# A change to a kernel

A Trainium2 kernel in Tile. Each change is traced through the code before it is run; then its result is given, and at the end why.

## The inputs

From the reference program:

~~~python
D_MODEL = 1024
BATCH = 1
SEQ = 1024
DEPTH = 1
DEC_BATCH = 8
DEC_SEQ = 1
PAST_LEN = 8192
PAGE_SIZE = 128
D_MIX = D_MODEL
GROUP_W = D_MIX // 4
S5_CH = 16
S5_GROUPS = GROUP_W // S5_CH
S5_P = 64
SSD_HEADDIM = 64
SSD_HEADS = GROUP_W // SSD_HEADDIM
SSD_NGROUPS = 2
SSD_N = 64
SSD_CONV = 4
SSD_XBC = GROUP_W + 2 * SSD_NGROUPS * SSD_N
SSD_CHUNK = 64
HG_EXPAND = 64
HG_HEADS = GROUP_W // HG_EXPAND
HG_DV = GROUP_W // HG_HEADS
LB_FLOOR = 1e-30
GLA_HEADS = 4
GLA_DK = GROUP_W // 2 // GLA_HEADS
GLA_DV = GROUP_W // GLA_HEADS
GLA_RANK = 16
GLA_TAU = 16.0
VEC_CHUNK = 32
D_FF = 4 * D_MODEL
EPS = 1e-6
SPLITS = (GROUP_W,
          GROUP_W, SSD_XBC, SSD_HEADS,
          HG_HEADS * HG_EXPAND, HG_HEADS * HG_EXPAND, HG_HEADS * HG_DV, GROUP_W,
          GLA_HEADS * GLA_DK, GLA_HEADS * GLA_DK, GLA_HEADS * GLA_DV, GROUP_W, GLA_RANK)
N_IN = sum(SPLITS)
SPLIT_POINTS = tuple(int(v) for v in np.cumsum(SPLITS)[:-1])
_first_inputs = setup_inputs
~~~

The reference program's inputs, by name, type and shape:

~~~text
x_prompt: float32 [1, 1024, 1024]
x_sample: float32 [8, 1, 1024]
state_s5_re: float32 [1, 8, 16, 64]
state_s5_im: float32 [1, 8, 16, 64]
state_ssd_conv: float32 [1, 8, 3, 512]
state_ssd: float32 [1, 8, 4, 64, 64]
state_hgrn: float32 [1, 8, 4, 64, 64]
state_gla: float32 [1, 8, 4, 32, 64]
norm_mix_g: float32 [1, 1024]
w_in: float32 [1, 1024, 2836]
s5_lam_re: float32 [1, 16, 64]
s5_lam_im: float32 [1, 16, 64]
s5_log_dt: float32 [1, 16]
s5_b_re: float32 [1, 16, 64, 16]
s5_b_im: float32 [1, 16, 64, 16]
s5_c_re: float32 [1, 16, 16, 64]
s5_c_im: float32 [1, 16, 16, 64]
s5_d: float32 [1, 256]
s5_w_glu: float32 [1, 256, 256]
s5_b_glu: float32 [1, 256]
ssd_conv_w: float32 [1, 4, 512]
ssd_conv_b: float32 [1, 512]
ssd_dt_bias: float32 [1, 4]
ssd_a_log: float32 [1, 4]
ssd_d: float32 [1, 4]
ssd_norm_g: float32 [1, 256]
hg_lb_logits: float32 [1, 256]
hg_norm_g: float32 [1, 256]
gla_w_gk2: float32 [1, 16, 128]
gla_b_gk: float32 [1, 128]
gla_norm_g: float32 [1, 64]
w_out: float32 [1, 1024, 1024]
norm_mlp_g: float32 [1, 1024]
w_up: float32 [1, 1024, 4096]
w_down: float32 [1, 4096, 1024]
norm_final_g: float32 [1024]
~~~

## The kernel

This version passes the check below. Parts that the changes do not touch are left out, as marked.

~~~python
import math
from contextlib import ExitStack
import numpy as np
import concourse.bass as bass
import concourse.tile as tile
from concourse import mybir
F32 = mybir.dt.float32
F32R = mybir.dt.float32r
I32 = mybir.dt.int32
AF = mybir.ActivationFunctionType
OP = mybir.AluOpType
T = 1032
TP = 1024
NS = 8
HW = [512, 520]
H0 = [0, 512]
CK = [[(0, 512)], [(0, 260), (260, 520)]]
WM = 520
EPS = 1e-6
MAGIC = 12582912.0
IN_TILES = {
    'u0': 'u', 'u1': 'u',
    'z0': [(256, 384)], 'z1': [(384, 512)],
    'x0': [(512, 640)], 'x1': [(640, 768)], 'x2': [(768, 896)], 'x3': [(896, 1024)],
    'hq0': [(1028, 1156)], 'hq1': [(1156, 1284)],
    'hf0': [(1284, 1412)], 'hf1': [(1412, 1540)],
    'hi0': [(1540, 1668)], 'hi1': [(1668, 1796)],
    'hg0': [(1796, 1924)], 'hg1': [(1924, 2052)],
    'gq0': [(2052, 2180)], 'gk0': [(2180, 2308)],
    'gv0': [(2308, 2436)], 'gv1': [(2436, 2564)],
    'gg0': [(2564, 2692)], 'gg1': [(2692, 2820)],
    'dl': [(2820, 2836), 16, (1024, 1028), 92],
}
IN_ORDER = ['u0', 'u1', 'hi0', 'hi1', 'hf0', 'hf1', 'hq0', 'hq1', 'dl', 'gk0', 'gq0', 'gv0', 'gv1',
            'x0', 'x1', 'x2', 'x3', 'hg0', 'hg1', 'gg0', 'gg1', 'z0', 'z1']
S5_PERM = np.arange(256).reshape(8, 2, 16).transpose(1, 2, 0).reshape(256)
def _layout(items):
    d, o = {}, 0
    for n, w in items:
        d[n] = (o, w)
        o += w
    return d, o
PRM, NPRM = _layout([('g1', 8), ('g2', 8), ('gf', 8), ('cw', 16), ('cb', 4), ('dtb', 4), ('alog', 4),
                     ('dsk', 2), ('sng', 2), ('lbl', 2), ('hng', 2), ('bgk', 1), ('gng', 1), ('wgk', 128)])
PS5, NPS5 = _layout([('lre', 8), ('lim', 8), ('ldt', 8), ('bglu', 2), ('Bre', 128), ('Bim', 128), ('Cre', 128),
                     ('Cim', 128), ('sd', 128), ('dsel', 16), ('iota', 128), ('wglu', 512)])
CST, NCST = _layout([('ident', 128), ('tri', 128), ('mneg', 128), ('o1024', 128), ('bo64', 128), ('o256', 128),
# ... lines 48 to 50 left out
    def put(n, v):
        o, w = CST[n]
        c[:, o:o + w] = v
# ... lines 54 to 71 left out
class Prio:
    def __init__(self, tc, off):
        self.tc, self.off = tc, off
    def __enter__(self):
        self.tc.cur_priority += self.off
    def __exit__(self, *a):
        self.tc.cur_priority -= self.off
def width(ap):
    return int(np.prod(ap.shape[1:]))
class Kern:
    def __init__(self, tc, ctx, I, O):
        self.tc, self.nc, self.ctx, self.I, self.O = tc, tc.nc, ctx, I, O
        self.uid = 0
        self.pe = self.lat = self.dlat = 0.0
    def first(self):
        return Prio(self.tc, -1000000)
    def n(self, s):
        self.uid += 1
        return f"{s}_{self.uid}"
    def b(self, shape, name='t'):
        pool, tag, nb = self.here[:3]
        return pool.tile([128] + list(shape), F32, tag='b' + tag, name=self.n(name), bufs=nb)
    def q8(self, shape, name='t'):
        pool, tag = self.here[:2]
        return pool.tile([128] + list(shape), F32, tag='q' + tag, name=self.n(name), bufs=2)
    def sm(self, shape, tag, dt=F32, bufs=1):
        return self.smp.tile([128] + list(shape), dt, tag=tag, name=self.n(tag), bufs=bufs)
    def px(self, name='px'):
        tags = self.here[3]
        tags.append(tags.pop(0))
        return self.ps.tile([128, 512], F32, tag=tags[0], name=self.n(name), bufs=2)
    def pm(self, name='pm'):
        return self.ps.tile([128, 512], F32, tag='pm', name=self.n(name), bufs=4)
    def prm(self, n):
        o, w = PRM[n]
        return self.PR[:, o:o + w]
    def p5(self, n):
        o, w = PS5[n]
        return self.P5[:, o:o + w]
    def cst(self, n):
        o, w = CST[n]
        return self.CS[:, o:o + w]
    def act(self, out, in_, f=AF.Copy, **k):
        self.lat += 250 + width(out) / 1.2
        return self.nc.scalar.activation(out, in_, f, **k)
    def dve(self, out):
        self.lat += 90 + width(out) / 0.96
    def tt(self, out, a, b_, op=OP.mult):
        self.dve(out)
        return self.nc.vector.tensor_tensor(out, a, b_, op)
    def ts(self, out, a, s1, s2=None, op0=OP.mult, op1=None):
        self.dve(out)
        if s2 is None:
            return self.nc.vector.tensor_scalar(out, a, s1, None, op0=op0)
        return self.nc.vector.tensor_scalar(out, a, s1, s2, op0=op0, op1=op1)
    def stt(self, out, a, s, b_, op0, op1):
        self.dve(out)
        return self.nc.vector.scalar_tensor_tensor(out, a, s, b_, op0=op0, op1=op1)
    def cp(self, out, a):
        self.dve(out)
        return self.nc.vector.tensor_copy(out, a)
    def after(self, inst, other):
        self.tc.add_manual_dep(inst.ins, other.ins.name, mybir.DependencyInfo(mybir.DependencyClass.NoSync, mybir.DependencyReason.DATA),
                               reason='order')
    def mm(self, out, l, r, start=True, stop=True, token=None):
        n, m = width(r), width(l)
        if l.dtype == F32R:
            self.pe += n / 2.4
        elif m > 64:
            self.pe += 426 if n < 128 else 1.7 * n
        else:
            self.pe += max(80, 1.05 * n) if m > 32 else max(34, 0.58 * n)
        i = self.nc.tensor.matmul(out, l, r, start=start, stop=stop)
        if token:
            self.tc.stamp_issue_order_token(i.ins, token)
        return i
    def dma(self, out, in_):
        self.dlat = 3200
        return self.nc.sync.dma_start(out, in_)
    def tr(self, out, in_, k=128, base=0):
        self.pe += 109
        o = CST['ident'][0]
        return self.nc.tensor.transpose(out, in_, self.CS[base:base + k, o + base:o + base + k])
    def split(self, hi, lo, x):
        self.act(hi, x)
        self.tt(lo, x, hi.bitcast(F32), OP.subtract)
    def mixed(self, hf, k, x):
        w = HW[hf]
        if 'dbg' in self.O:
            self.dma(self.O['dbg'][k, :, H0[hf]:H0[hf] + w], x[:, :w])
        if self.M[hf] is None:
            self.dma(self.MX[hf][k], x[:, :w])
            self.stored[hf].append(k)
        else:
            self.mix_split(hf, k, x)
    def mix_split(self, hf, k, x):
        M, w = self.M[hf], HW[hf]
        self.split(M[:, k, :w], M[:, 8 + k, :w], x[:, :w])
    def mix_load(self, hf, ks):
        w = HW[hf]
        for k in ks:
            x = self.mp.tile([128, WM], F32, tag='b', name=self.n('mx'), bufs=13)
            self.dma(x[:, :w], self.MX[hf][k])
            self.mix_split(hf, k, x)
    def wprep(self, src, off=-1000000, parts=1, pool=None, pin=False):
        with Prio(self.tc, off):
            pool, nb = (pool, 4) if pool else (self.wp, 2)
            raw = pool.tile([128, 1024], F32, tag='raw', name=self.n('raw'), bufs=2)
            hi = pool.tile([128, 1024], F32R, tag='hi', name=self.n('hi'), bufs=nb)
            lo = pool.tile([128, 1024], F32R, tag='lo', name=self.n('lo'), bufs=nb)
            for c in range(0, 1024, 1024 // parts):
                c = slice(c, c + 1024 // parts)
                d = self.nc.sync.dma_start(raw[:, c], src[:, c])
                if pin:
                    self.tc.keep_in_program_order(d)
                self.split(hi[:, c], lo[:, c], raw[:, c])
        return hi, lo
    def mm3(self, hf, ps, whi, wlo, xhi, xlo, start, stop):
        for a, (w, x) in enumerate(((whi, xhi), (whi, xlo), (wlo, xhi))):
            for p, (c0, c1) in zip(ps, CK[hf]):
                self.mm(p[:, :c1 - c0], w, x[:, c0:c1], start=start and a == 0, stop=stop and a == 2)
    def rstd(self, out, ssq, newton=True):
        self.act(out, ssq, AF.Ln, bias=self.epsb)
        self.act(out, out, AF.Exp, scale=-0.5)
        if newton:
            n = out.shape[-1]
            t = self.sp.tile([128, 512], F32, tag='nw', name=self.n('nw'), bufs=1)[:, :n]
            self.tt(t, out, out)
            self.stt(t, ssq, EPS, t, OP.add, OP.mult)
            self.ts(t, t, -0.5, 1.5, OP.mult, OP.add)
            self.last = self.tt(out, out, t)
# ... lines 203 to 217 left out
    def drive(self, main, *strands):
        active = [[g, 0.0, None, [], here] for g, here in strands]
        main_ok, main_on, main_here = None, True, (None, None, None, ['px', 'py'])
        while main_on or active:
            can = main_on and (main_ok is None or main_ok())
            ready = [a for a in active if (a[2] is None or a[2]()) and not a[3]]
            a = min(ready, key=lambda a: a[1]) if ready else None
            if a and (a[1] <= self.pe or not can):
                self.pe = max(self.pe, a[1])
                self.lat = self.dlat = 0.0
                a[2], self.here = None, a[4]
                try:
                    r = next(a[0])
                except StopIteration:
                    active.remove(a)
                    for q in active:
                        if a in q[3]:
                            q[3].remove(a)
                            q[1] = max(q[1], self.pe + self.wait())
                    continue
                a[1] = self.pe + self.wait()
                if isinstance(r, list):
                    a[3] = [[g, a[1], None, [], a[4]] for g in r]
                    active += a[3]
                else:
                    a[2] = r
            else:
                assert can, "neither can go on"
                self.here = main_here
                try:
                    main_ok = next(main)
                except StopIteration:
                    main_on = False
    def wait(self):
        return self.lat * 1.5 + self.dlat + 400
    def need(self, hf, *names):
        return lambda: self.done[hf].issuperset(names)
    def setup(self):
        tc, nc, ctx = self.tc, self.nc, self.ctx
        pool = lambda n, **k: ctx.enter_context(tc.tile_pool(name=n, bufs=1, **k))
        self.cpool = pool("cp")
        self.wp = pool("wp")
        self.sp = pool("sp")
        self.hp = pool("hp")
        self.dp = pool("dp", space=bass.MemoryType.DRAM)
        self.ps = pool("ps", space=bass.MemoryType.PSUM)
        self.PR = self.cpool.tile([128, NPRM], F32, name='PR')
        self.CS = self.cpool.tile([128, NCST], F32, name='CS')
        self.MK = self.cpool.tile([128, 80], I32, name='MK')
        with Prio(tc, -4000000):
            nc.sync.dma_start(self.PR, self.I['prm'])
        self.epsb = self.cpool.tile([128, 1], F32, name='epsb')
        nc.vector.memset(self.epsb, EPS)
        self.PJ = [{n: self.dp.tile([64, 1024] if n in ('u0', 'u1') else [128, w], F32, name=f'pj{n}{h}') for n in IN_ORDER}
                   for h, w in enumerate(HW)]
        self.XD = [[self.dp.tile([128, w], F32, name=f'xd{h}{n}') for n in range(8)] for h, w in enumerate(HW)]
        self.MX = [[self.dp.tile([128, w], F32, name=f'mx{h}{n}') for n in range(8)] for h, w in enumerate(HW)]
        self.PJS = [self.dp.tile([128, NS], F32, name=f'pjs{s}') for s in range(2)]
        self.rpool = None
        self.steps = [None, None]
        self.stored = [[], []]
        self.X, self.M, self.done = [None, None], [None, None], [set(), set()]
    def slab(self, name):
        return self.hp.tile([128, 16, WM], F32R, tag='H', name=self.n(name), bufs=1)
    def right(self, name):
        if self.rpool is not None:
            self.rpool.close()
        self.rpool = ExitStack()
        return self.rpool.enter_context(self.tc.tile_pool(name=name, bufs=1, reuse_waits='tile', side='right'))
    def slab_right(self, name):
        return self.right(name).tile([128, 16, WM], F32R, name=name)
    def rows(self, name):
        return self.hp.tile([128, WM], F32, tag='R', name=self.n(name), bufs=2)
    def prep_x(self, hf):
        nc, w = self.nc, HW[hf]
        Hs = self.slab('xB') if hf else self.slab_right('xA')
        self.X[hf] = Hs
        for k in range(8):
            if hf:
                x, sq = (self.sp.tile([128, WM], F32, tag='io', name=self.n(n), bufs=4)[:, :w] for n in ('x', 'sq'))
            else:
                x, sq = (self.b([WM], n)[:, :w] for n in ('x', 'sq'))
            d = nc.sync.dma_start(x, self.I['xT'][k, :, H0[hf]:H0[hf] + w])
            if hf:
                self.tc.keep_in_program_order(d)
            else:
                if k in (0, 2, 4):
                    self.W0.append(self.wprep(self.I['w_in'][k // 2], 0, 1 if k else 2))
            g = self.prm('g1')[:, k:k + 1]
            self.act(Hs[:, k, :w], x, AF.Copy, scale=g)
            with Prio(self.tc, 0 if hf else 500000):
                self.act(sq, x, AF.Square)
            self.stt(Hs[:, 8 + k, :w], x, g, Hs[:, k, :w].bitcast(F32), OP.mult, OP.subtract)
            yield sq
    def sum_rows(self, hf, ps, x, start, stop):
        for p, (c0, c1) in zip(ps, CK[hf]):
            self.mm(p[:, :c1 - c0], self.cst('o1024'), x[:, c0:c1], start, stop)
    def row_factors(self, hf, ps):
        R = self.rows('R')
        for p, (c0, c1) in zip(ps, CK[hf]):
            self.rstd(R[:, c0:c1], p[:, :c1 - c0])
        return R
    def square_factors(self, hf, ssq):
        ps = [self.px() for _ in CK[hf]]
        self.sum_rows(hf, ps, ssq, True, True)
        with self.first():
            return self.row_factors(hf, ps)
    def product(self, hf, wt, Hs):
        hi, lo = wt
        ps = [self.pm() for _ in CK[hf]]
        w = HW[hf]
        for k in range(8):
            s = slice(k * 128, (k + 1) * 128)
            self.mm3(hf, ps, hi[:, s], lo[:, s], Hs[:, k, :w], Hs[:, 8 + k, :w], k == 0, k == 7)
            yield
        return [(p[:, :c1 - c0], c0, c1) for p, (c0, c1) in zip(ps, CK[hf])]
    def inproj(self, hf):
        Hs, pend = self.X[hf], []
        ssq = self.sp.tile([128, WM], F32, tag='ssq', name=self.n('ssq'), bufs=1) if hf == 0 else None
        pr = [self.ps.tile([128, 512], F32, tag='py', name='pr', bufs=2)] if hf == 0 else None
        for i, name in enumerate(IN_ORDER):
            if hf == 0 and 4 <= i < 12:
                with self.first():
                    sq = next(self.px1)
                    if i == 4:
                        self.cp(ssq, sq)
                    else:
                        self.tt(ssq, ssq, sq, OP.add)
            if hf == 0 and i == 16:
                ps = [self.pm() for _ in CK[1]]
                self.sum_rows(1, ps, ssq, True, True)
                with self.first():
                    self.R1 = self.row_factors(1, ps)
            wt = self.W0.pop(0) if self.W0 else self.wprep(self.I['w_in'][i])
            ps = yield from self.product(hf, wt, Hs)
            if i == 1 and hf == 0:
                for k in range(8):
                    self.sum_rows(hf, pr, self.sq0[k], k == 0, k == 7)
                with self.first():
                    self.R0 = self.row_factors(hf, pr)
                self.R0_ins = self.last
                self.done[0].add('R0')
            pend.append((name, ps))
            if hf or i >= 2:
                for a in pend:
                    with self.first():
                        self.spill(hf, self.R1 if hf else self.R0, *a)
                pend = []
    def spill(self, hf, R, name, ps):
        nc, w = self.nc, HW[hf]
        e = self.sp.tile([128, WM], F32, tag='io', name=self.n('ev'), bufs=4)
        if name in ('u0', 'u1'):
            for p, c0, c1 in ps:
                n1 = min(c1, 512)
                a, nn = c0 // 4, (n1 - c0) // 4
# ... lines 373 to 388 left out
        self.done[hf].add(name)
    def get(self, hf, name):
        t = self.b([WM], name)
        self.dma(t[:, :HW[hf]], self.PJ[hf][name])
        return t
    def s5_setup(self):
        nc, P = self.nc, self.p5
        s5 = self.s5p
        self.P5 = s5.tile([128, NPS5], F32, name='P5')
# ... lines 398 to 409 left out
        c1 = 6.28125
# ... lines 411 to 425 left out
        self.L = L = s5.tile([128, 2, 8, 5], F32, name='Lpow')
# ... lines 427 to 462 left out
        def cmul(ore, oim, a_re, a_im, b_re, b_im, t1, t2, neg_im=False):
            self.tt(t1, a_re, b_re)
            self.tt(t2, a_im, b_im)
            self.tt(ore, t1, t2, OP.subtract)
            self.tt(t1, a_re, b_im)
            self.tt(t2, a_im, b_re)
            if neg_im:
                self.stt(oim, t1, -1.0, t2, OP.mult, OP.subtract)
            else:
                self.tt(oim, t1, t2, OP.add)
# ... lines 473 to 476 left out
        W = self.q8([2, 8, 128], 'W')
        self.Q = s5.tile([128, 2, 8, 128], F32, name='Q')
# ... lines 479 to 512 left out
        self.sn, self.cs = s5.tile([128, 8, 128], F32, name='sn'), s5.tile([128, 8, 128], F32, name='cs')
# ... lines 514 to 518 left out
        self.m4 = s5.tile([128, 8], F32, name='m4')
        self.ts(a4, ar, 4.0)
        self.aexp(self.m4, a4, w)
        self.G = s5.tile([128, 2, 8, 128], F32, name='G')
# ... lines 523 to 539 left out
        Kd = self.dp.tile([2, 16, 8, 7, 16], F32, name='Kd')
        z = self.sm([2, 48], 's5z')
        nc.vector.memset(z, 0.0)
        self.nc.gpsimd.dma_start(bass.AP(tensor=Kd.tensor, offset=Kd.offset, ap=[[224, 128], [112, 2], [1, 48]]), z)
# ... lines 544 to 548 left out
        self.TT = s5.tile([128, 8, 128], F32, name='TT')
# ... lines 550 to 556 left out
        self.hc = s5.tile([128, 2, 8], F32, name='hc')
        self.hl = s5.tile([128, 2, 8], F32, name='hl')
        nc.vector.memset(self.hl, 0.0)
        nc.vector.memset(self.hc, 0.0)
    def s5(self, hf):
        nc = self.nc
        ns = 8 * hf
        N = 128 + ns
        yd = self.dp.tile([128, 8, N], F32, name=f'yd{hf}')
        yield self.need(hf, 'u0', 'u1')
        U = self.q8([8, 128 + 2 * ns], 'U')
# ... lines 568 to 576 left out
        Y = self.q8([8, N], 'Y')
# ... lines 578 to 691 left out
    def vtok(self, v):
        V = self.b([4, 128], 'V')
        p = self.px()
        for c in range(4):
            self.tr(p[:, c * 128:(c + 1) * 128], v[:, c * 128:(c + 1) * 128])
        self.act(V, p.rearrange("p (a b) -> p a b", a=4))
        return V
    def srows(self, vs):
        p = self.px()
        for i in range(2):
            self.tr(p[:8, i * 128:(i + 1) * 128], vs[i][:, 512:520])
        s = self.sm([256], 'srow')
        self.act(s[:8], p[:8, :256])
        return s
    def gated(self, hf, nm, q, k, f, vn, Tp, H, sel, state, o_state, p_state, mixi, gn, gates):
        nc = self.nc
        KD = 128 // H
        w = HW[hf]
        vs = [self.get(hf, n) for n in vn]
        S = self.smp.tile([128, Tp, 5, 64], F32, tag=nm + 'S', name=self.n('S'))
# ... lines 712 to 716 left out
        Q = self.q8([Tp, H, 512], 'Q')
        nc.gpsimd.memset(Q, 0.0)
        yield
        V = [self.vtok(v) for v in vs]
        if hf:
            sv = self.dp.tile([8, 256], F32, name=nm + 'sv')
            self.dma(sv, self.srows(vs)[:8])
        pr = []
# ... lines 725 to 737 left out
        D = self.b([16, 32], 'D')
        self.tt(D, self.cst('id32')[:, None, :].to_broadcast([128, 16, 32]), dg[:, :16, None].to_broadcast([128, 16, 32]))
        P = self.q8([16, 128], 'P')
        nc.gpsimd.memset(P, 0.0)
        F = [None] * Tp
        yield [self.levels(t, Tp, H, KD, Q, k[t], f[t], D, P, F) for t in range(Tp)]
        for b_ in range(4):
# ... lines 745 to 767 left out
        for ot in range(2):
# ... lines 769 to 781 left out
        if hf:
            po = self.px('pos')
            sts, qbs = [], []
            for t in range(Tp):
# ... lines 786 to 790 left out
                qb = self.smp.tile([128, H, 8], F32, tag=nm + 'qb', name=self.n('qb'), bufs=Tp)
                nc.vector.memset(qb, 0.0)
                bc = lambda x: x[t][:, 512:520, None].to_broadcast([128, 8, 64])
                self.tt(st, st, bc(f))
                self.tt(vb, vb, bc(k))
                self.tt(st, st, vb, OP.add)
                self.dma(o_state[:, t], st)
                for s in range(H):
                    r = slice(s * KD, s * KD + KD)
                    self.cp(qb[r, s], q[t][r, 512:520])
                sts.append(st)
                qbs.append(qb)
            yield
            for t in range(Tp):
                for s in range(H):
                    h = t * H + s
                    for b_ in range(8):
                        self.mm(po[64 * (h % 2):64 * (h % 2) + 64, (h // 2) * 8 + b_:(h // 2) * 8 + b_ + 1], sts[t][:, b_],
                                qbs[t][:, s, b_:b_ + 1])
            for ot in range(2):
                self.act(o[ot][:, 512:520], po[:, ot * 8:ot * 8 + 8])
        sq, rs = (self.q8([2, WM], n) for n in ('osq', 'ors'))
        for ot in range(2):
            self.act(sq[:, ot, :w], o[ot][:, :w], AF.Square)
        yield self.need(hf, *gates)
        for ot in range(2):
            for c0, c1 in CK[hf]:
                p = self.px()
                self.mm(p[:, :c1 - c0], self.cst('bo64'), sq[:, ot, c0:c1])
                self.act(rs[:, ot, c0:c1], p[:, :c1 - c0], AF.Ln, bias=self.epsb)
        self.act(rs[:, :, :w], rs[:, :, :w], AF.Exp, scale=-0.5)
        for ot in range(2):
            gt = self.get(hf, gates[ot])
            self.stt(gt[:, :w], o[ot][:, :w], gn[ot], gt[:, :w], OP.mult, OP.mult)
            self.tt(gt[:, :w], gt[:, :w], rs[:, ot, :w])
            self.mixed(hf, mixi + ot, gt)
    def levels(self, t, Tp, H, KD, Q, kt, ft, D, P, F):
# ... lines 828 to 830 left out
        at = slice(t * Hc, (t + 1) * Hc)
        for l in range(7):
# ... lines 833 to 869 left out
            nf = self.smp.tile([128, n2], F32, tag=f'F{l}', name=self.n('F'), bufs=2)
# ... lines 871 to 885 left out
    def hgrn_setup(self):
        lb, t = self.sm([2], 'lb'), self.sm([2], 'lbt')
        lg = self.prm('lbl')
        self.tt(t, lg, lg, OP.subtract)
        self.act(t, t, AF.Exp)
        self.nc.vector.reciprocal(lb, t)
        self.tt(t, t, lb)
        self.tt(lb, t, t, OP.subtract)
        self.lbf, self.ol = self.sm([2], 'lbf'), self.sm([2], 'lbo')
        self.ts(self.lbf, lb, 1e-30, None, OP.max)
        self.ts(self.ol, lb, -1.0, 1.0, OP.mult, OP.add)
    def hgrn(self, hf):
# ... lines 898 to 900 left out
        for i in range(2):
# ... lines 902 to 908 left out
            k.append(sn)
        q = [self.get(hf, f'hq{i}') for i in range(2)]
        yield from self.gated(hf, 'hg', q, k, f, ['hi0', 'hi1'], 2, 2, self.cst('sel2'), self.I['st_hg'], self.O['s_hg'], self.O['p_hg'],
                   4, [self.prm('hng')[:, i:i + 1] for i in range(2)], ['hg0', 'hg1'])
    def gla(self, hf):
        w = HW[hf]
        yield self.need(hf, 'dl', 'gq0', 'gk0', 'gv0', 'gv1')
        dl = self.get(hf, 'dl')
        yield
        al, t1 = self.b([WM], 'al'), self.b([WM], 'gt')
        bg = self.prm('bgk')
        for c0, c1 in CK[hf]:
            p = self.px()
            self.mm(p[:, :c1 - c0], self.prm('wgk')[:16], dl[:16, c0:c1])
            self.act(t1[:, c0:c1], p[:, :c1 - c0], AF.Abs, bias=bg)
            self.ts(al[:, c0:c1], p[:, :c1 - c0], bg, 0.0, OP.add, OP.min)
        self.act(t1[:, :w], t1[:, :w], AF.Exp, scale=-1.0)
        self.act(t1[:, :w], t1[:, :w], AF.Ln, bias=1.0)
        self.tt(al[:, :w], al[:, :w], t1[:, :w], OP.subtract)
        self.act(al[:, :w], al[:, :w], AF.Exp, scale=1.0 / 16)
        q = self.get(hf, 'gq0')
        self.ts(q[:, :w], q[:, :w], 32.0 ** -0.5)
        k = self.get(hf, 'gk0')
        yield from self.gated(hf, 'gl', [q], [k], [al], ['gv0', 'gv1'], 1, 4, self.cst('sel4'), self.I['st_gl'], self.O['s_gl'],
                   self.O['p_gl'], 6, [self.prm('gng')] * 2, ['gg0', 'gg1'])
    def ssd_setup(self):
        self.halo = self.smp.tile([128, 4, 3], F32, tag='halo', name='halo')
        self.nc.vector.memset(self.halo, 0.0)
        self.da = self.smp.tile([128, 4], F32, tag='da', name='da')
        self.aexp(self.da, self.prm('alog'), 4)
    def ssd_steps(self, hf):
        nc = self.nc
        yield self.need(hf, 'dl')
        dl = self.get(hf, 'dl')
        yield
        p = self.px()
        for c in range(4):
            self.tr(p[:, c * 4:c * 4 + 4], dl[32:36, c * 128:(c + 1) * 128], 4, 32)
        W = 20
        g = lambda n: self.sm([W], 'dt' + n)
        x = g('x')
        nc.vector.memset(x, 0.0)
        dtb = self.prm('dtb')
        self.tt(x[:, :16].rearrange("p (c h) -> p c h", h=4), p[:, :16].rearrange("p (c h) -> p c h", h=4),
                dtb[:, None, :].to_broadcast([128, 4, 4]), OP.add)
        if hf:
            self.tr(p[:8, 32:36], dl[32:36, 512:520], 4, 32)
            self.tt(x[:8, 16:], p[:8, 32:36], dtb[:8], OP.add)
        nx, e, d, s, s2, y, dt_ = (g(c) for c in 'nedsqyt')
        self.ts(nx, x, -1.0)
        self.tt(nx, nx, x, OP.min)
        self.aexp(e, nx, W)
        self.ts(d, e, 2.0, None, OP.add)
        nc.vector.reciprocal(d, d)
        self.tt(s, e, d)
        self.tt(s2, s, s)
        self.ts(y, s2, 2.0 / 15, 2.0 / 13, OP.mult, OP.add)
        for j in (11, 9, 7, 5, 3, 1):
            self.tt(y, y, s2)
            self.ts(y, y, 2.0 / j, None, OP.add)
        self.tt(y, y, s)
        self.stt(dt_, x, 0.0, y, OP.max, OP.add)
        la = g('l')
        v = lambda t: t.rearrange("p (c h) -> p c h", h=4)
        self.stt(v(la), v(dt_), -1.0, self.da[:, None, :].to_broadcast([128, 5, 4]), OP.mult, OP.mult)
        yield
        p = self.px()
        self.mm(p[:, 0:16], self.cst('tri'), la[:, :16])
        self.mm(p[:, 64:80], self.cst('ones'), la[:, :16])
        cum, tot, wt = g('c'), g('o'), g('w')
        self.cp(cum[:, :16], p[:, 0:16])
        self.cp(tot[:, :16], p[:, 64:80])
        self.tt(wt[:, :16], tot[:, :16], cum[:, :16], OP.subtract)
        self.act(wt[:, :16], wt[:, :16], AF.Exp)
        dec = self.sm([4, 2], 'dec')
        tv = tot[:, :16].rearrange("p (c g s) -> p c g s", g=2, s=2)
        for g_ in range(2):
            r = slice(64 * g_, 64 * g_ + 64)
            self.act(dec[r], tv[r, :, g_], AF.Exp)
        yield
        p = self.px()
        self.tr(p[:16, :128], cum[:, :16])
        cr = self.sm([128], 'cr')
        self.cp(cr[:16], p[:16, :128])
        cd = self.dp.tile([16, 128], F32, name=f'cd{hf}')
        self.dma(cd, cr[:16])
        self.steps[hf] = dt_, la, cum, wt, dec, cd
        self.done[hf].add('steps')
    def ssd(self, hf):
# ... lines 998 to 1025 left out
        X, B, C = xa[:2], xa[2], xa[3]
        dt_, la, cum, wt, dec, cd = self.steps[hf]
        E = self.q8([16, 128], 'E')
        self.dma(E, bass.AP(tensor=cd.tensor, offset=cd.offset, ap=[[0, 128], [1, 2048]]))
        V, Vw = self.q8([2, 4, 256], 'V'), None
        V, Vw = V[:, 0], V[:, 1]
        for c0 in (0, 2):
# ... lines 1033 to 1041 left out
        S = self.smp.tile([128, 5, 2, 64], F32, tag='ssS', name=self.n('S'))
# ... lines 1043 to 1063 left out
        for g_ in range(2):
# ... lines 1065 to 1072 left out
        for g_ in range(2):
# ... lines 1074 to 1082 left out
        for g_ in range(2):
# ... lines 1084 to 1094 left out
        if hf:
            ds = self.sm([4], 'ds')
            self.act(ds[:8], la[:8, 16:], AF.Exp)
            sr = self.srows(X)
            srv = sr[:8].rearrange("p (h v) -> p h v", v=64)
            self.tt(srv, srv, dt_[:8, 16:, None].to_broadcast([8, 4, 64]))
            sd = self.dp.tile([8, 256], F32, name='ssdv')
            dd = self.dp.tile([8, 4], F32, name='ssdd')
            self.dma(sd, sr[:8])
            self.dma(dd, ds[:8])
            db = self.sm([8, 2], 'sdb')
            for g_ in range(2):
                self.dma(db[64 * g_:64 * g_ + 64], bass.AP(tensor=dd.tensor, offset=dd.offset + g_ * 2, ap=[[0, 64], [4, 8], [1, 2]]))
            pos = [self.px('pos') for _ in range(2)]
            for s_ in range(2):
                st, vb = self.b([8, 64], 'sst'), self.b([8, 64], 'svb')
                self.dma(st, self.I['st_ssd'][:, s_])
                for g_ in range(2):
                    self.dma(vb[64 * g_:64 * g_ + 64], bass.AP(tensor=sd.tensor, offset=sd.offset + (2 * g_ + s_) * 64,
                                                               ap=[[0, 64], [256, 8], [1, 64]]))
                self.tt(st, st, db[:, :, s_:s_ + 1].to_broadcast([128, 8, 64]))
                self.tt(vb, vb, B[:, 512:520, None].to_broadcast([128, 8, 64]))
                self.tt(st, st, vb, OP.add)
                self.dma(self.O['s_ssd'][:, s_], st)
                yield
                for g_ in range(2):
                    r = slice(64 * g_, 64 * g_ + 64)
                    for b_ in range(8):
                        self.mm(pos[g_][64 * s_:64 * s_ + 64, b_:b_ + 1], st[r, b_], C[r, 512 + b_:513 + b_])
            for g_ in range(2):
                self.act(y[g_][:, 512:520], pos[g_][:, :8])
        sq = []
        yield self.need(hf, 'z0', 'z1')
        for g_ in range(2):
            z = self.get(hf, f'z{g_}')
            self.stt(y[g_][:, :w], X[g_][:, :w], self.prm('dsk')[:, g_:g_ + 1], y[g_][:, :w], OP.mult, OP.add)
            self.tt(y[g_][:, :w], y[g_][:, :w], z[:, :w])
            q = self.b([WM], 'ysq')
            self.act(q[:, :w], y[g_][:, :w], AF.Square)
            sq.append(q)
        yield
        rs = self.b([WM], 'yrs')
        for c0, c1 in CK[hf]:
# ... lines 1138 to 1141 left out
        for g_ in range(2):
            self.stt(y[g_][:, :w], y[g_][:, :w], self.prm('sng')[:, g_:g_ + 1], rs[:, :w], OP.mult, OP.mult)
            self.mixed(hf, 2 + g_, y[g_])
    def sumsq(self, hf, x, n, ssq):
        w = HW[hf]
        if n == 0:
            self.act(ssq[:, :w], x, AF.Square)
        else:
            sq = self.sp.tile([128, WM], F32, tag='io', name=self.n('sq'), bufs=4)
            self.act(sq[:, :w], x, AF.Square)
            self.tt(ssq[:, :w], ssq[:, :w], sq[:, :w], OP.add)
    def outproj(self, hf):
        nc, w = self.nc, HW[hf]
        H2 = self.slab('h2')
        ssq = self.sp.tile([128, WM], F32, tag='ssq', name=self.n('ssq'), bufs=1)
        for n in range(8):
            wt = self.wprep(self.I['w_out'][n])
            x = self.sp.tile([128, WM], F32, tag='io', name=self.n('x2'), bufs=4)[:, :w]
# ... lines 1160 to 1170 left out
    def mlp(self, hf, H2, ssq):
        nc, w = self.nc, HW[hf]
        X2 = self.fp.tile([128, 8, WM], F32, tag='X2', name=self.n('X2'), bufs=1)
        for n in range(8):
            nc.sync.dma_start(X2[:, n, :w], self.XD[hf][n])
        R = None
        for fb in range(8):
            A = []
            for f in range(4):
                wt = self.wprep(self.I['w_up'][fb * 4 + f])
                a = self.fp.tile([128, 2, WM], F32R, tag='a', name=self.n('a'), bufs=4)
                ps = yield from self.product(hf, wt, H2)
                if R is None:
                    R = self.square_factors(hf, ssq)
                with self.first():
                    for p, c0, c1 in ps:
                        r = self.sp.tile([128, WM], F32, tag='io', name=self.n('r'), bufs=4)[:, :c1 - c0]
# ... lines 1188 to 1207 left out
        ssq = self.sp.tile([128, WM], F32, tag='ssq', name=self.n('ssq'), bufs=1)
# ... lines 1209 to 1213 left out
        R = self.square_factors(hf, ssq)
# ... lines 1215 to 1218 left out
    def close(self, A, X2, ssq):
        nc = self.nc
        W = [self.wprep(self.I['w_dn'][7, q], pool=self.late, pin=True) for q in range(4)]
        for c0, c1 in CK[1]:
            for n in range(8):
                hi, lo = W[n // 2]
                p = self.pm()[:, :c1 - c0]
                for f in range(4):
                    s = slice(n % 2 * 512 + f * 128, n % 2 * 512 + f * 128 + 128)
                    for a, (wt, i) in enumerate(((hi, 0), (hi, 1), (lo, 0))):
                        self.mm(p, wt[:, s], A[f][:, i, c0:c1], f == 0 and a == 0, f == 3 and a == 2)
                yield
                x = X2[:, n, c0:c1]
                sq = ssq[:, c0:c1] if n == 0 else self.sp.tile([128, WM], F32, tag='io', name=self.n('sq'), bufs=4)[:, c0:c1]
                with self.first():
                    self.tt(x, p, x, OP.add)
                    self.act(sq, x, AF.Square)
                    if 0 < n < 7:
                        self.tt(ssq[:, c0:c1], ssq[:, c0:c1], sq, OP.add)
                    self.act(x, x, AF.Copy, scale=self.prm('gf')[:, n:n + 1])
            p = self.px()[:, :c1 - c0]
            self.mm(p, self.cst('o1024'), ssq[:, c0:c1], True, False)
            self.mm(p, self.cst('o1024'), sq, False, True)
            with self.first():
                R = self.rows('R')[:, c0:c1]
                self.rstd(R, p)
                for n in range(0, 8, 2):
                    x = X2[:, n:n + 2, c0:c1]
                    self.tt(x, x, R[:, None].to_broadcast([128, 2, c1 - c0]))
                    nc.sync.dma_start(self.O['y'][n:n + 2, :, H0[1] + c0:H0[1] + c1].rearrange("n p c -> p n c"), x)
    def main(self):
        yield from self.inproj(0)
        self.yp = self.right('yp')
        self.done[0].add('yp')
        yield from self.inproj(1)
        yield self.need(0, 'mix')
        a = yield from self.outproj(0)
        self.fp = self.right('fp')
        yield from self.mlp(0, *a)
        yield self.need(1, 'mix')
        self.tc.keep_in_program_order(self.nc.scalar.preload_act_table_set('natural_log_exp_and_others'))
        a = yield from self.outproj(1)
        self.mid.close()
        self.late = self.ctx.enter_context(self.tc.tile_pool(name="late", bufs=1, reuse_waits='tile'))
        yield from self.mlp(1, *a)
    def side(self):
        yield from self.s5_setup()
        self.hgrn_setup()
        self.ssd_setup()
        yield from self.s5(0)
        yield from self.hgrn(0)
        yield from self.ssd(0)
        self.done[0].add('ssd')
        yield from self.s5(1)
        self.s5p_close()
        mb = self.mid.enter_context(self.tc.tile_pool(name="mb", bufs=1, reuse_waits='tile'))
        self.M[1] = mb.tile([128, 16, WM], F32R, name='mixB')
        self.mix_load(1, self.stored[1])
        self.here[3][:] = ['px', 'py']
        yield [self.hgrn(1), self.ssd_steps(1)]
        yield from self.gla(1)
        yield from self.ssd(1)
        self.done[1].add('mix')
    def side2(self):
        yield self.need(0, 'yp')
        self.here[0] = self.yp
        yield from self.ssd_steps(0)
        yield from self.gla(0)
        self.M[0] = self.slab_right('mixA')
        self.mix_load(0, self.stored[0])
        yield self.need(0, 'ssd')
        self.done[0].add('mix')
    def run(self):
# ... lines 1292 to 1294 left out
        self.smp = es.enter_context(tc.tile_pool(name="smp", bufs=1))
        self.carry = {n: self.smp.tile([128, t, 64], F32, tag='ca' + n, name='ca' + n) for n, t in (('hg', 2), ('gl', 1), ('ss', 2))}
        self.mid = mid = ExitStack()
        self.mp = mid.enter_context(tc.tile_pool(name="mp", bufs=1))
        e5 = ExitStack()
        self.s5p = e5.enter_context(tc.tile_pool(name="s5p", bufs=1))
        self.s5p_close = e5.close
        here = [self.mp, '', 13, ['px']]
        self.here, self.W0 = here, []
        with Prio(self.tc, -2000000):
            self.sq0 = list(self.prep_x(0))
        self.px1 = self.prep_x(1)
        self.drive(self.main(), (self.side(), here), (self.side2(), [None, 'y', 7, ['py']]))
        self.rpool.close()
OUTS = {
# ... lines 1310 to 1313 left out
def lay_in(d):
    f = np.float32
    A = lambda n: np.asarray(d[n])
# ... lines 1317 to 1321 left out
    tiles = []
    for n in IN_ORDER:
        rs = IN_TILES[n]
        if rs == 'u':
            i = int(n[1])
            t = w[:, S5_PERM[i * 128:(i + 1) * 128]]
        else:
            t = np.concatenate([w[:, r[0]:r[1]] if isinstance(r, tuple) else np.zeros((1024, r), f) for r in rs], 1)
        tiles.append(t.reshape(8, 128, 128).transpose(1, 0, 2).reshape(128, 1024))
    out['w_in'] = c(np.stack(tiles))
    wo = A('w_out')[0]
    wo = np.concatenate([wo[S5_PERM], wo[256:]], 0)
    out['w_out'] = c(wo.reshape(8, 128, 8, 128).transpose(2, 1, 0, 3).reshape(8, 128, 1024))
    out['w_up'] = c(A('w_up')[0].reshape(8, 128, 32, 128).transpose(2, 1, 0, 3).reshape(32, 128, 1024))
    out['w_dn'] = c(A('w_down')[0].reshape(8, 4, 128, 4, 2, 128).transpose(0, 3, 2, 4, 1, 5).reshape(8, 4, 128, 1024))
    out['cst'], out['msk'] = host_consts()
    ch = lambda v, k: v.reshape(k, 128).T
    pr = np.zeros((128, NPRM), f)
    def put(n, v):
        o, wd = PRM[n]
        pr[:, o:o + wd] = v
    put('g1', ch(A('norm_mix_g')[0], 8))
    put('g2', ch(A('norm_mlp_g')[0], 8))
    put('gf', ch(A('norm_final_g'), 8))
    put('cw', A('ssd_conv_w')[0].reshape(4, 4, 128).transpose(2, 1, 0).reshape(128, 16))
    put('cb', ch(A('ssd_conv_b')[0], 4))
    put('dtb', np.broadcast_to(A('ssd_dt_bias')[0], (128, 4)))
    put('alog', np.broadcast_to(A('ssd_a_log')[0], (128, 4)))
    put('dsk', ch(np.repeat(A('ssd_d')[0], 64), 2))
    put('sng', ch(A('ssd_norm_g')[0], 2))
    put('lbl', ch(A('hg_lb_logits')[0], 2))
    put('hng', ch(A('hg_norm_g')[0], 2))
    put('bgk', ch(A('gla_b_gk')[0], 1))
    put('gng', np.tile(A('gla_norm_g')[0], 2)[:, None])
    pr[:16, PRM['wgk'][0]:PRM['wgk'][0] + 128] = A('gla_w_gk2')[0]
    out['prm'] = pr
    p5 = np.zeros((128, NPS5), f)
    def put5(n, v):
        o, wd = PS5[n]
        p5[:, o:o + wd] = v
    gp = lambda v: v.reshape((8, 2, 64) + v.shape[2:]).transpose((1, 2, 0) + tuple(range(3, v.ndim + 1))).reshape(128, -1)
    put5('lre', gp(A('s5_lam_re')[0]))
    put5('lim', gp(A('s5_lam_im')[0]))
# ... lines 1365 to 1404 left out
def build(tc, I, O):
    with ExitStack() as ctx:
        Kern(tc, ctx, I, O).run()
def kernel(**inputs):
    import concourse.bacc as _bacc
    from concourse.bass_utils import run_bass_kernel_spmd as _run
    nc = _bacc.Bacc("TRN2", target_bir_lowering=False, num_devices=1)
    arrays = {f"in_{k}_dram": v for k, v in lay_in(inputs).items()}
    I = {k[3:-5]: nc.dram_tensor(k, v.shape, mybir.dt.from_np(v.dtype), kind="ExternalInput").ap() for k, v in arrays.items()}
    O = {k: nc.dram_tensor(f"out_{k}_dram", s, F32, kind="ExternalOutput").ap() for k, s in OUTS.items()}
    with tile.TileContext(nc, schedule_with_timeline_sim=True) as tc:
        build(tc, I, O)
    r = _run(nc, [arrays], core_ids=[0])
    return lay_out({k: r.results[0][f"out_{k}_dram"] for k in OUTS})
~~~

## The check

Each version is built for the chip and then run in the instruction-level simulator with its race detector on. The run must end, and the outputs must be finite and agree with the reference within bounds. A version can fail by a data race, a semaphore race, a deadlock, NaN or inf, wrong values, a read of memory that it has not written, or a refusal by the build. The simulator fills memory that was never written with NaN and refuses most reads of bytes that still belong to an earlier tile. Tile gives a tile its slot at its first write; tiles of one tag take their slots in the order in which the code first writes them, while other ready work may be reordered; a deadlock over slots is found when the kernel is built.

## Change 1, to the kernel above

~~~diff
--- before.py
+++ after.py
@@ -29,9 +29,8 @@
     'gq0': [(2052, 2180)], 'gk0': [(2180, 2308)],
     'gv0': [(2308, 2436)], 'gv1': [(2436, 2564)],
     'gg0': [(2564, 2692)], 'gg1': [(2692, 2820)],
-    'dl': [(2820, 2836), 16, (1024, 1028), 92],
 }
-IN_ORDER = ['u0', 'u1', 'hi0', 'hi1', 'hf0', 'hf1', 'hq0', 'hq1', 'dl', 'gk0', 'gq0', 'gv0', 'gv1',
+IN_ORDER = ['u0', 'u1', 'hi0', 'hi1', 'hf0', 'hf1', 'hq0', 'hq1', 'gk0', 'gq0', 'gv0', 'gv1',
             'x0', 'x1', 'x2', 'x3', 'hg0', 'hg1', 'gg0', 'gg1', 'z0', 'z1']
 S5_PERM = np.arange(256).reshape(8, 2, 16).transpose(1, 2, 0).reshape(256)
 def _layout(items):
@@ -266,6 +265,9 @@
         self.MK = self.cpool.tile([128, 80], I32, name='MK')
         with Prio(tc, -4000000):
             nc.sync.dma_start(self.PR, self.I['prm'])
+            self.wdl = self.cpool.tile([128, 8, 32], F32, name='wdl')
+            nc.sync.dma_start(self.wdl, self.I['w_dl'])
+            self.tt(self.wdl, self.wdl, self.prm('g1')[:, :, None].to_broadcast([128, 8, 32]))
         self.epsb = self.cpool.tile([128, 1], F32, name='epsb')
         nc.vector.memset(self.epsb, EPS)
         self.PJ = [{n: self.dp.tile([64, 1024] if n in ('u0', 'u1') else [128, w], F32, name=f'pj{n}{h}') for n in IN_ORDER}
@@ -275,7 +277,7 @@
         self.PJS = [self.dp.tile([128, NS], F32, name=f'pjs{s}') for s in range(2)]
         self.rpool = None
         self.steps = [None, None]
-        self.stored = [[], []]
+        self.stored, self.pdl, self.DL = [[], []], [None, None], [None, None]
         self.X, self.M, self.done = [None, None], [None, None], [set(), set()]
     def slab(self, name):
         return self.hp.tile([128, 16, WM], F32R, tag='H', name=self.n(name), bufs=1)
@@ -308,7 +310,20 @@
             with Prio(self.tc, 0 if hf else 500000):
                 self.act(sq, x, AF.Square)
             self.stt(Hs[:, 8 + k, :w], x, g, Hs[:, k, :w].bitcast(F32), OP.mult, OP.subtract)
+            if k == 0:
+                dl = self.ps.tile([128, 512], F32, tag='py', name=self.n('dl'), bufs=2)
+            for j in range(4):
+                self.mm(dl[32 * j:32 * j + 32, :128 + (w - 512) * (j == 3)], self.wdl[:, k], x[:, 128 * j:w if j == 3 else 128 * j + 128],
+                        k == 0, k == 7)
+            self.pdl[hf] = dl
             yield sq
+    def spill_dl(self, hf, R):
+        w, dl = HW[hf], self.smp.tile([128, 136], F32, name=f'dl{hf}')
+        for j in range(4):
+            r, c1 = slice(32 * j, 32 * j + 32), HW[hf] if j == 3 else 128 * j + 128
+            self.tt(dl[r, :c1 - 128 * j], self.pdl[hf][r, :c1 - 128 * j], R[r, 128 * j:c1])
+        self.DL[hf] = dl
+        self.done[hf].add('dl')
     def sum_rows(self, hf, ps, x, start, stop):
         for p, (c0, c1) in zip(ps, CK[hf]):
             self.mm(p[:, :c1 - c0], self.cst('o1024'), x[:, c0:c1], start, stop)
@@ -348,14 +363,15 @@
                 self.sum_rows(1, ps, ssq, True, True)
                 with self.first():
                     self.R1 = self.row_factors(1, ps)
+                    self.spill_dl(1, self.R1)
             wt = self.W0.pop(0) if self.W0 else self.wprep(self.I['w_in'][i])
             ps = yield from self.product(hf, wt, Hs)
             if i == 1 and hf == 0:
-                for k in range(8):
-                    self.sum_rows(hf, pr, self.sq0[k], k == 0, k == 7)
+                self.sum_rows(hf, pr, self.sq0, True, True)
                 with self.first():
                     self.R0 = self.row_factors(hf, pr)
-                self.R0_ins = self.last
+                    self.R0_ins = self.last
+                    self.spill_dl(0, self.R0)
                 self.done[0].add('R0')
             pend.append((name, ps))
             if hf or i >= 2:
@@ -802,13 +818,12 @@
                 qbs.append(qb)
             yield
             for t in range(Tp):
+                out = po[64 * t:64 * t + 64, :8 * H].rearrange("p (s b) -> p s b", b=8)
+                for b_ in range(8):
+                    self.mm(out[:, :, b_], sts[t][:, b_], qbs[t][:, :, b_])
                 for s in range(H):
                     h = t * H + s
-                    for b_ in range(8):
-                        self.mm(po[64 * (h % 2):64 * (h % 2) + 64, (h // 2) * 8 + b_:(h // 2) * 8 + b_ + 1], sts[t][:, b_],
-                                qbs[t][:, s, b_:b_ + 1])
-            for ot in range(2):
-                self.act(o[ot][:, 512:520], po[:, ot * 8:ot * 8 + 8])
+                    self.act(o[h // 2][64 * (h % 2):64 * (h % 2) + 64, 512:520], po[64 * t:64 * t + 64, s * 8:s * 8 + 8])
         sq, rs = (self.q8([2, WM], n) for n in ('osq', 'ors'))
         for ot in range(2):
             self.act(sq[:, ot, :w], o[ot][:, :w], AF.Square)
@@ -913,13 +928,15 @@
     def gla(self, hf):
         w = HW[hf]
         yield self.need(hf, 'dl', 'gq0', 'gk0', 'gv0', 'gv1')
-        dl = self.get(hf, 'dl')
-        yield
+        dl = self.DL[hf]
         al, t1 = self.b([WM], 'al'), self.b([WM], 'gt')
         bg = self.prm('bgk')
-        for c0, c1 in CK[hf]:
+        for j0, j1 in ((0, 4),) if hf == 0 else ((0, 2), (2, 4)):
             p = self.px()
-            self.mm(p[:, :c1 - c0], self.prm('wgk')[:16], dl[:16, c0:c1])
+            c0, c1 = j0 * 128, w if j1 == 4 else j1 * 128
+            for j in range(j0, j1):
+                r, a = slice(32 * j, 32 * j + 16), j * 128
+                self.mm(p[:, a - c0:min(a - c0 + 136, c1 - c0) if j == 3 else a - c0 + 128], self.prm('wgk')[r], dl[r, :128 + (c1 - 512 if j == 3 else 0)])
             self.act(t1[:, c0:c1], p[:, :c1 - c0], AF.Abs, bias=bg)
             self.ts(al[:, c0:c1], p[:, :c1 - c0], bg, 0.0, OP.add, OP.min)
         self.act(t1[:, :w], t1[:, :w], AF.Exp, scale=-1.0)
@@ -939,21 +956,19 @@
     def ssd_steps(self, hf):
         nc = self.nc
         yield self.need(hf, 'dl')
-        dl = self.get(hf, 'dl')
-        yield
+        dl = self.DL[hf]
         p = self.px()
-        for c in range(4):
-            self.tr(p[:, c * 4:c * 4 + 4], dl[32:36, c * 128:(c + 1) * 128], 4, 32)
+        self.tr(p[:, :128], dl[:, :128])
         W = 20
         g = lambda n: self.sm([W], 'dt' + n)
         x = g('x')
         nc.vector.memset(x, 0.0)
         dtb = self.prm('dtb')
-        self.tt(x[:, :16].rearrange("p (c h) -> p c h", h=4), p[:, :16].rearrange("p (c h) -> p c h", h=4),
+        self.tt(x[:, :16].rearrange("p (c h) -> p c h", h=4), p[:, :128].rearrange("p (c m) -> p c m", m=32)[:, :, 16:20],
                 dtb[:, None, :].to_broadcast([128, 4, 4]), OP.add)
         if hf:
-            self.tr(p[:8, 32:36], dl[32:36, 512:520], 4, 32)
-            self.tt(x[:8, 16:], p[:8, 32:36], dtb[:8], OP.add)
+            self.tr(p[:8, 128:160], dl[96:128, 128:136], 32, 96)
+            self.tt(x[:8, 16:], p[:8, 144:148], dtb[:8], OP.add)
         nx, e, d, s, s2, y, dt_ = (g(c) for c in 'nedsqyt')
         self.ts(nx, x, -1.0)
         self.tt(nx, nx, x, OP.min)
@@ -1105,7 +1120,12 @@
             db = self.sm([8, 2], 'sdb')
             for g_ in range(2):
                 self.dma(db[64 * g_:64 * g_ + 64], bass.AP(tensor=dd.tensor, offset=dd.offset + g_ * 2, ap=[[0, 64], [4, 8], [1, 2]]))
-            pos = [self.px('pos') for _ in range(2)]
+            pos = self.px('pos')
+            cb = self.sm([2, 8], 'scb')
+            nc.vector.memset(cb, 0.0)
+            for g_ in range(2):
+                r = slice(64 * g_, 64 * g_ + 64)
+                self.cp(cb[r, g_], C[r, 512:520])
             for s_ in range(2):
                 st, vb = self.b([8, 64], 'sst'), self.b([8, 64], 'svb')
                 self.dma(st, self.I['st_ssd'][:, s_])
@@ -1117,12 +1137,11 @@
                 self.tt(st, st, vb, OP.add)
                 self.dma(self.O['s_ssd'][:, s_], st)
                 yield
-                for g_ in range(2):
-                    r = slice(64 * g_, 64 * g_ + 64)
-                    for b_ in range(8):
-                        self.mm(pos[g_][64 * s_:64 * s_ + 64, b_:b_ + 1], st[r, b_], C[r, 512 + b_:513 + b_])
+                out = pos[64 * s_:64 * s_ + 64, :16].rearrange("p (g b) -> p g b", b=8)
+                for b_ in range(8):
+                    self.mm(out[:, :, b_], st[:, b_], cb[:, :, b_])
             for g_ in range(2):
-                self.act(y[g_][:, 512:520], pos[g_][:, :8])
+                self.act(y[g_][:, 512:520], pos[:, g_ * 8:g_ * 8 + 8])
         sq = []
         yield self.need(hf, 'z0', 'z1')
         for g_ in range(2):
@@ -1302,7 +1321,12 @@
         here = [self.mp, '', 13, ['px']]
         self.here, self.W0 = here, []
         with Prio(self.tc, -2000000):
-            self.sq0 = list(self.prep_x(0))
+            for k, sq in enumerate(self.prep_x(0)):
+                if k == 0:
+                    self.sq0 = sq
+                else:
+                    with Prio(self.tc, 500000):
+                        self.tt(self.sq0, self.sq0, sq, OP.add)
         self.px1 = self.prep_x(1)
         self.drive(self.main(), (self.side(), here), (self.side2(), [None, 'y', 7, ['py']]))
         self.rpool.close()
@@ -1329,6 +1353,8 @@
             t = np.concatenate([w[:, r[0]:r[1]] if isinstance(r, tuple) else np.zeros((1024, r), f) for r in rs], 1)
         tiles.append(t.reshape(8, 128, 128).transpose(1, 0, 2).reshape(128, 1024))
     out['w_in'] = c(np.stack(tiles))
+    t = np.concatenate([w[:, 2820:2836], w[:, 1024:1028], np.zeros((1024, 12), f)], 1)
+    out['w_dl'] = c(t.reshape(8, 128, 32).transpose(1, 0, 2))
     wo = A('w_out')[0]
     wo = np.concatenate([wo[S5_PERM], wo[256:]], 0)
     out['w_out'] = c(wo.reshape(8, 128, 8, 128).transpose(2, 1, 0, 3).reshape(8, 128, 1024))
@@ -1353,7 +1379,8 @@
     put('hng', ch(A('hg_norm_g')[0], 2))
     put('bgk', ch(A('gla_b_gk')[0], 1))
     put('gng', np.tile(A('gla_norm_g')[0], 2)[:, None])
-    pr[:16, PRM['wgk'][0]:PRM['wgk'][0] + 128] = A('gla_w_gk2')[0]
+    for j in range(4):
+        pr[32 * j:32 * j + 16, PRM['wgk'][0]:PRM['wgk'][0] + 128] = A('gla_w_gk2')[0]
     out['prm'] = pr
     p5 = np.zeros((128, NPS5), f)
     def put5(n, v):
~~~

### Trace

1. Hunks in order.
- `IN_TILES`/`IN_ORDER`: 'dl' is dropped; 22 tiles; later indices shift down by one; `PJ` loses 'dl'.
- `setup`: new `wdl` [128,8,32] in `cp`, loaded by DMA, scaled by g1.
- `setup`: new lists `pdl`, `DL`.
- `prep_x`: new PSUM tile `dl`, tag 'py' (bufs=2); four fp32 matmuls per k into partitions 32j..32j+32; new `spill_dl` into `smp` tiles `dl0`, `dl1` [128,136].
- `inproj`: `spill_dl(1)` at i==16, `spill_dl(0)` at i==1; one `sum_rows` over `sq0`.
- `gated`: `po` written through a strided view, evacuated per head.
- `gla`: reads `DL[hf]`; four K=16 matmuls at partition 32j into `px` tiles.
- `ssd_steps`: one 128-wide transpose, plus one at base 96.
- `ssd`: one `pos` tile, masked `cb`.
- `run`: `sq0` summed on VectorE.
- `lay_in`: `w_dl`; `wgk` copied to four quadrants.

2. `wdl`. The host packs columns 2820:2836 at 0:16, 1024:1028 at 16:20 and zeros at 20:32. Scaling rows by `g1[:, k]` replaces the scaling of x, since the matmul reads raw `x`. DMA, `tt` and matmul all name the same tile, so Tile orders them. `wdl` and the two `dl` tiles of `spill_dl` add 1 KiB plus 2×544 B, too small to sum.

3. `dl` accumulation in `prep_x`. Do the four groups in one bank disturb each other? For k=0, j=0..3 each has `start`, writing partitions 0-31, 32-63, 64-95, 96-127. The Trainium skill (PSUM — Partial Sum Buffer) states that a first matmul clears bits over the bank only on the quadrants it writes, so groups in different quadrants are independent. All four contract over K=128 from partition 0: one row tile, four column tiles, which may share a bank. Widths: hf=0 all 128; hf=1, j=3 is `x[:, 384:520]`, 136, matching `128 + 8`. k=7 stops all four. Closed.

4. `spill_dl`. `R[r, 128*j:c1]` is SBUF, `pdl` is PSUM, so one PSUM input only, and all operands start at 32j. R comes from `o1024` with 128 output partitions, so every quadrant holds the factors. For hf=0 columns 128:136 of `dl0` stay unwritten; `gla` reads `128 + (c1-512)` = 128 columns for hf=0, and `ssd_steps` reads `dl[96:128, 128:136]` only under `if hf`, where j=3 wrote 136 columns. No unwritten read.

5. Slots of 'py' (two). Order of first writes: `dl`(0) in `prep_x(0)`, slot A; `pr` at i==1, slot B. Both are released after `row_factors` and `spill_dl(0)`, traced at i==1. `dl`(1) is first written at i==4 and last read at i==16, holding one slot throughout. Other 'py' users: `side2` starts after `need(0,'yp')`, past `inproj(0)`; main's `px()` is used in `square_factors`, `mlp` and `close`, later; `side` gets 'py' after `s5(1)`. `spill_dl(1)` needs R1, which needs `ssq`, 'R' slot two, and 'pm' tiles; none of these waits for `dl`(1) to give up its 'py' slot. The hf=1 `x` (tag 'io', 4 slots) gains matmul readers, which need only a free 'py' slot. No cycle is seen.

6. `sq0`. `sq0` is the first `sq` tile; k=1..7 add into it, and one matmul against `o1024` sums it. The same total as eight accumulating matmuls. The other `sq` tiles are released earlier than before, easing tag 'b'. The conditions `4 <= i < 12` and `i == 16` still fall within 0..21. `done[1]` gets 'dl' earlier, with `DL[1]` set on the line before.

7. `gated`. The lines that create `o`, `st` and `vb` are left out. Tp=2,H=2: t=0 writes partitions 0-63, t=1 64-127, columns s*8+b_; the output view has 2 columns at step 8, matching `qbs[t][:, :, b_]`. Tp=1,H=4: columns 0..31. Each matmul has start and stop, so clearing bits leaves earlier columns' data readable. K=128 throughout, one row tile. Evacuation for h=1, t=0: in partitions 0-63, out 64-127 on ScalarE; the Trainium skill does not say whether this partition shift is refused, so it stays open, and it is traced after the code of step 8.

8. `gla`, hf=0. The loop is `((0, 4),)`: one tile `p = self.px()`, one bank, c0=0, c1=512. Matmuls:
- j=0: lhsT `wgk[0:16]`, rhs `dl[0:16, :128]`, out `p[:, 0:128]`.
- j=1: partitions 32:48, out `p[:, 128:256]`.
- j=2: partitions 64:80, out `p[:, 256:384]`.
- j=3: partitions 96:112, out `p[:, 384:min(520,512)]` = 384:512.
Shapes agree and `wgk` is present at each quadrant. Do the four writes collide? The Trainium skill (TensorE: Matmul & The Clock Gate) states that the row tile follows the operands' start partition, and that small-K matmuls in distinct row groups run concurrently, starting about 4 ns apart; program order of start and end does not keep them from overlapping. Here the row tiles are 0, 32, 64, 96. Every output has M=128, so each covers all four quadrants of the same bank. The PSUM page named in step 3 states that different row tiles cannot access one bank at once, that software must synchronise them, and that such writes raise a collision at four or more fp32 columns; these have 128. What orders them? `self.mm` is called without `token`, no `after` follows, and the four are traced back to back with no instruction between. Tile gives two TensorE writes to one tile queue order only. Nothing separates j=0 from j=1: a PSUM bank conflict. The old code had one K=16 matmul per tile, so it never met this.

9. `gla`, hf=1. (0,2): `p[:, 0:128]`, `p[:, 128:256]` from rows 0 and 32. (2,4): c0=256, c1=520; j=2 writes 0:128, j=3 writes 128:min(264,264), 136 columns, rhs 136. Values are right, and the same conflict recurs in pairs.

10. `ssd_steps`. `tr(p[:, :128], dl[:, :128])` gives p[token, 32c+m]; `[:, :, 16:20]` picks the dt columns of chunk c, as packed in step 2. For hf=1, `p[:8, 128:160]` holds channels 0..31 of the sample tokens; 144:148 is m=16..19. That second transpose (32 rows at base 96) shares the bank with the first, but the `tt` reading `p` lies between, and Tile serialises same-bank accesses of two engines, which orders it.

11. `ssd`. `cb` is zeroed, then `cb[r, g_]` takes C of group g_, so the full K=128 product yields group g_ only. `pos[64*s_.., g*8+b]` and the read `pos[:, g_*8:g_*8+8]` match the old layout; all 128 partitions × 16 columns are written over s_=0,1. One row tile.

12. Weighing. The conflict in step 8 is certain on any schedule: four adjacent matmuls from four row tiles into one bank with no semaphore, met in `gla(0)`. Possible but unsupported by printed lines are a build refusal of operands starting at partition 96 or of the shifted ScalarE copy in step 7. The version should fail by a PSUM bank conflict in the `gla` gate matmuls.

Verdict before the run: it fails with a data race (chance of passing: 12 in 100).

### Result

The version failed with a data race.

~~~text
PsumBankConflict: PSUM bank conflict (core 0): PE WRITE(px_334_1947) and the earlier PE WRITE(px_334_1947) both use PSUM bank 1, partitions 0-31, and nothing orders them: the earlier instruction is PE instruction #888 and engine PE is only synchronized with PE instructions through #882. PSUM collision: two Tensor Engine matmuls from different row tiles (stationary operands at SBUF partitions 0 and 32, tiling mode 32x128) write the same PSUM bank quadrant (partitions 0-127 and 0-127) without ordering. The PE array runs different row tiles of one tiling mode concurrently; on trn2 this is NRT error 1004 (PSUM_COLLISION) at 4 or more fp32 columns per matmul and silently wrong sums at 1-2 columns.
Prior Instruction I-1948 :  PE Matmult wait:S[DVE_49]>=416 out=[dt.float32@px_334_1947_set:[[512, 128], [1, 128]]] in=[dt.float32@dl0_503_set:[[136, 16], [1, 128]], dt.float32@PR_72_set+62:[[190, 16], [1, 128]]] start_tensor_calc=True stop_tensor_calc=True tile_size=(32, 128) tile_position=(0, 0) 
Current Instruction I-1949 :  PE Matmult out=[dt.float32@px_334_1947_set+128:[[512, 128], [1, 128]]] in=[dt.float32@dl0_503_set+4352:[[136, 16], [1, 128]], dt.float32@PR_72_set+6142:[[190, 16], [1, 128]]] start_tensor_calc=True stop_tensor_calc=True tile_size=(32, 128) tile_position=(32, 0) 
~~~

## Trying a fix

Step 8 found this fault: I-1948 and I-1949 are the j=0 and j=1 gate matmuls of `gla(0)`, row tiles 0 and 32, both writing `px_334_1947` in PSUM bank 1. A repair must give each row tile its own PSUM tile; step 9's pairs share the loop.

~~~diff
--- before.py
+++ after.py
@@ -932,10 +932,8 @@
         al, t1 = self.b([WM], 'al'), self.b([WM], 'gt')
         bg = self.prm('bgk')
-        for j0, j1 in ((0, 4),) if hf == 0 else ((0, 2), (2, 4)):
+        for j in range(4):
             p = self.px()
-            c0, c1 = j0 * 128, w if j1 == 4 else j1 * 128
-            for j in range(j0, j1):
-                r, a = slice(32 * j, 32 * j + 16), j * 128
-                self.mm(p[:, a - c0:min(a - c0 + 136, c1 - c0) if j == 3 else a - c0 + 128], self.prm('wgk')[r], dl[r, :128 + (c1 - 512 if j == 3 else 0)])
+            r, c0, c1 = slice(32 * j, 32 * j + 16), j * 128, w if j == 3 else j * 128 + 128
+            self.mm(p[:, :c1 - c0], self.prm('wgk')[r], dl[r, :c1 - c0])
             self.act(t1[:, c0:c1], p[:, :c1 - c0], AF.Abs, bias=bg)
             self.ts(al[:, c0:c1], p[:, :c1 - c0], bg, 0.0, OP.add, OP.min)
~~~

Each matmul now has its own tile, so live row tiles sit in different banks; when a slot comes round again, its next write waits for the ScalarE and VectorE reads that followed the old matmul. Widths are 128, and 136 only for j=3 of the second half, all written. At most the two 'py' slots of `gla(0)` are needed, each freed by its own reads. The main risk is a later, hidden fault in the rewritten sample-token matmuls or left-out lines. Chance of passing: 80 in 100.

The patched version passed the check.

The run confirms that separate `px` tiles for the four row tiles remove the conflict, for both halves; the patched version was not run on a chip. The patch cures the fault and keeps the whole change. It gives up shared evacuation: `act` and `ts` now run four times per half, against once for hf=0 and twice for hf=1. In `gla(0)` two 'py' slots let at most two of the matmuls overlap. The feared second fault did not show. Separate PSUM tiles are one repair and not the only one, although the text before the patch says that a repair must give them: a semaphore wait that holds each matmul until the one before it has finished, or operands that start at one partition, would also keep the rule.

## Why change 1 failed

The rule is in the Trainium skill, "PSUM — Partial Sum Buffer": different row tiles of one tiling mode may not write one bank × quadrant unsynchronised, even at disjoint columns. At four or more fp32 columns the chip raises error 1004, so these 128-column writes would harm a chip too. Before the change each `px` tile in `gla` took one matmul, always from row 0.

The trace in hindsight. Step 8 decided it. Step 9's conflict for hf=1 was not reported by the run of the failing version, which names only the hf=0 pair; the patched version removes both.

Step 7 rested on left-out lines for `o`, `st` and `vb`. Step 10's closure rested on Tile ordering the two transposes through the `tt` between them. The patch leaves both places as they were, and the patched version passed with them.

The doubts in steps 7 and 12, the partition-shifted `act` and the operands at base 96, are settled for the build and the check: the patched version holds both and passed. On a chip they were not run.

To carry over. When a change splits a small-K matmul into several whose operands start at different partitions (0, 32, 64, 96), check whether their outputs share a PSUM bank and quadrant. Disjoint columns do not separate row tiles. Give each its own PSUM tile, move the operands to one start partition, or have something other than queue order hold the later matmul until the earlier one has finished.
